# Two-layer hybrid transformer: gMLP, gated linear attention, softmax attention, gated MLP

A Trainium2 kernel in Tile, and a series of changes to it. Each change is traced through the code, then its result is given.

The kernel runs two layers over 512 input tokens and 256 context tokens, kept feature-major as eight 128-partition tiles. Each layer builds a normalised, modulated `h` split into two F32R parts, runs a gMLP, a gated linear attention and a softmax attention branch, merges them, projects, and ends with a gated MLP. TensorE forms most large products as three matmuls per k and column range in `mm3`, accumulating in the "big" PSUM tiles, while ScalarE and VectorE split operands and evacuate results. The three merges are generators (`mga`, `mgc`, `mgb`) advanced by `drain` and `due` counts between the instructions of other branches, with partial sums carried through `spill` in DRAM. Data dependences between tiles are tracked and synchronised automatically, tagged pools hand out a slot at a tile's first write, and `tc.issue_after(pace[0].ins)` adds extra order for the `ada` work.

## The inputs

The reference program's inputs, by name, type and shape:

~~~text
x: float32 [1, 512, 1024]
c: float32 [1, 1024]
ctx: float32 [1, 256, 1024]
c_ctx: float32 [1024]
w_ada: float32 [2, 1024, 6144]
b_ada: float32 [2, 6144]
norm1_g: float32 [2, 1024]
norm2_g: float32 [2, 1024]
w_in: float32 [2, 1024, 6432]
q_norm_g: float32 [2, 64]
k_norm_g: float32 [2, 64]
gmlp_norm_g: float32 [2, 512]
w_spatial: float32 [2, 4, 128, 128]
b_spatial: float32 [2, 4, 128]
w_alpha2: float32 [2, 2, 16, 256]
b_alpha: float32 [2, 2, 256]
gla_norm_g: float32 [2, 512]
w_br_a: float32 [2, 512, 1024]
w_br_b: float32 [2, 512, 1024]
w_br_c: float32 [2, 512, 1024]
w_out: float32 [2, 1024, 1024]
w_ffn_up: float32 [2, 1024, 5632]
conv_w: float32 [2, 3, 5632]
conv_b: float32 [2, 5632]
w_ffn_down: float32 [2, 2816, 1024]
final_norm_g: float32 [1024]
~~~

## The kernel

This version passes the check below. Parts that the changes do not touch are left out, as marked.

~~~python
import math
from contextlib import ExitStack
import numpy as np
import concourse.bass as bass
import concourse.tile as tile
from concourse import mybir
from concourse._compat import with_exitstack
F32 = mybir.dt.float32
F32R = mybir.dt.float32r
I32 = mybir.dt.int32
AF = mybir.ActivationFunctionType
ALU = mybir.AluOpType
PSUM = bass.MemoryType.PSUM
P = 128
D = 1024
KT = 8
TX = 512
TC = 256
TA = TX + TC
EPS = 1e-6
HID = 2816
NH = HID // P
GELU_C = 0.7978845608028654
GELU_A = 0.044715
RS2 = 0.7071067811865476
SWAP = [(i + 16) % 32 for i in range(32)]
C_N1, C_N2, C_BADA, C_QG, C_QGP, C_KG, C_KGP, C_GMG, C_BAL, C_GLG, C_CW, C_CB = (
    0, 8, 16, 64, 65, 66, 67, 68, 72, 76, 80, 80 + 132)
C_LAYER = 80 + 132 + 44
C_FNG = 2 * C_LAYER
C_EPS = C_FNG + 8
C_EPS4 = C_EPS + 1
NCV = C_EPS + 2
FB_W = (416, 512, 256)
@with_exitstack
def hybrid_kernel(ctx: ExitStack, tc: tile.TileContext, A: dict, out: bass.AP):
    nc = tc.nc
    V, S, G, TE = nc.vector, nc.scalar, nc.gpsimd, nc.tensor
    cnt = [0]
    ph = ["init"]
    pace = [None, None]
    def opened(name, bufs=1, **kw):
        cm = tc.tile_pool(name=name, bufs=bufs, **kw)
        return cm, cm.__enter__()
    def close(cm):
        cm.__exit__(None, None, None)
    def T(pl, shape, tag, dt=F32, bufs=None):
        cnt[0] += 1
        return pl.tile(shape, dt, tag=tag, name=f"{ph[0]}__{tag}_{cnt[0]}", **({} if bufs is None else {"bufs": bufs}))
    cp = ctx.enter_context(tc.tile_pool(name="const", bufs=1))
    wp = ctx.enter_context(tc.tile_pool(name="w", bufs=1))
    tp = ctx.enter_context(tc.tile_pool(name="tmp", bufs=1))
    hp = ctx.enter_context(tc.tile_pool(name="h", bufs=1))
    def tmp(w=TA, dt=F32):
        return T(tp, [P, w], "t", dt, bufs=4)
    def ftmp(w=TA, dt=F32):
        return T(tp, [P, w], "f", dt, bufs=2)
    ident = T(cp, [P, P], "ident")
    G.dma_start(out=ident, in_=A["ident"])
    cv = T(cp, [P, NCV], "cv")
    G.dma_start(out=cv, in_=A["cvec"])
    ones = T(cp, [P, 3, P], "ones")
    G.dma_start(out=ones, in_=A["ones"])
    mods = [T(cp, [P, 48, 2], f"mods{l}") for l in range(2)]
    amod = T(cp, [P, 8, 2], "amod")
    def wload(src, n=D):
        raw = T(wp, [P, D], "wr", bufs=4)
        nc.sync.dma_start(out=raw[:, :n], in_=src)
        return raw
    def ada_load(pl, src, nb):
        w = T(pl, [P, D], "wa", bufs=nb)
        nc.sync.dma_start(out=w, in_=src)
        return w
    def ada_tile(pl, cond, l, j, nb=2):
        w = ada_load(pl, A["w_ada"][l, j], nb)
        for i in range(2):
            junk = T(pl, [P, D], "junk", dt=mybir.dt.bfloat16, bufs=1)
            V.scalar_tensor_tensor(junk, w, 1.0, cond[:, i, :], ALU.mult, ALU.mult, accum_out=mods[l][:, j, i:i + 1])
    def ada(pl, cond, l, chunks, nb=2):
        for ch in chunks:
            for kt in range(KT):
                old, ph[0] = ph[0], f"ada{l}"
                with tc.issue_after(pace[0].ins):
                    ada_tile(pl, cond, l, ch * 8 + kt, nb)
                    if kt == KT - 1:
                        ada_bias(l, ch)
                ph[0] = old
                yield
    def first_mod(psf, k):
        raw = ada_load(condp, A["w_ada0"][k], 6)
        ps = T(psf, [P, 512], "fb")
        for q in range(KT):
            TE.matmul(out=ps[0:2, 0:P], lhsT=condT[:, 0, q, :], rhs=raw[:, q * P:(q + 1) * P],
                      start=(q == 0), stop=(q == KT - 1))
        b = C_BADA
        m = mods[0]
        with ExitStack() if k == 0 else tc.issue_after(pace[0].ins):
            ada_tile(condp, cond, 0, 8 + k, 6)
        S.activation(m[:, 8 + k, :], m[:, 8 + k, :], AF.Identity, bias=cv[:, b + 8 + k:b + 9 + k])
        V.scalar_tensor_tensor(amod[:, k, :], m[:, 8 + k, :], 1.0, cv[:, C_N1 + k:C_N1 + k + 1].to_broadcast([P, 2]),
                               ALU.add, ALU.mult)
        shr = T(xin, [2, P], "shr", bufs=2)
        S.copy(out=shr, in_=ps[0:2, 0:P])
        yield
        TE.transpose(ps[:, 256:258], shr, ident[0:2, 0:2])
        S.activation(m[:, k, :], ps[:, 256:258], AF.Identity, bias=cv[:, b + k:b + k + 1])
        yield
    def ada_bias(l, ch):
        c0 = l * C_LAYER + C_BADA + ch * 8
        m = mods[l][:, ch * 8:ch * 8 + 8, :]
        V.tensor_tensor(out=m, in0=m, in1=cv[:, c0:c0 + 8].unsqueeze(2).to_broadcast([P, 8, 2]), op=ALU.add)
    def drain(gen, n=None):
        while n is None or n > 0:
            if next(gen, "end") == "end":
                return
            if n is not None:
                n -= 1
    def ranges(W):
        return [(0, 0, TX)] if W == TX else [(0, 0, TX), (1, TX, TA)]
    def colmm(ps, lhsT, rhs, W):
        for _, a, b in ranges(W):
            TE.matmul(out=ps[:, a:b], lhsT=lhsT, rhs=rhs[:, a:b], start=True, stop=True)
    def rstd_of(ps, n):
        y0 = tmp()
        S.activation(y0[:, :n], ps, AF.Abs_reciprocal_sqrt, bias=cv[:, C_EPS:C_EPS + 1])
        y2 = tmp()
        S.activation(y2[:, :n], y0[:, :n], AF.Square, scale=RS2)
        V.scalar_tensor_tensor(y2[:, :n], ps, EPS, y2[:, :n], ALU.add, ALU.mult)
        V.scalar_tensor_tensor(y0[:, :n], y2[:, :n], 1.5, y0[:, :n], ALU.subtract, ALU.mult, reverse0=True)
        return y0
    def acc_sq(ss, first, x):
        n = x.shape[-1]
        if first:
            S.activation(ss[:, :n], x, AF.Square)
        else:
            sq = tmp()
            S.activation(sq[:, :n], x, AF.Square)
            V.tensor_tensor(out=ss[:, :n], in0=ss[:, :n], in1=sq[:, :n], op=ALU.add)
    def norm_r(ss, n, psb, tag):
        ps = T(psb, [P, 512], tag)
        TE.matmul(out=ps[:, :n], lhsT=ones[:, 0, :], rhs=ss[:, :n], start=True, stop=True)
        return rstd_of(ps[:, :n], n)
    def htiles():
        return ([T(hp, [P, TA], "hh", F32R, bufs=8) for _ in range(KT)],
                [T(hp, [P, TA], "hl", F32R, bufs=8) for _ in range(KT)])
    def set_amod(l, gcol, scale_ch):
        c = l * C_LAYER + gcol
        V.scalar_tensor_tensor(amod, mods[l][:, scale_ch * 8:scale_ch * 8 + 8, :], 1.0,
                               cv[:, c:c + 8].unsqueeze(2).to_broadcast([P, 8, 2]), ALU.add, ALU.mult)
    def h_tile(l, x, k, rg, r, shift_ch, h):
        i, a, b = rg
        n = b - a
        t = tmp()
        sh = mods[l][:, shift_ch * 8 + k, i:i + 1]
        hi, lo = h[0][k][:, a:b], h[1][k][:, a:b]
        V.scalar_tensor_tensor(t[:, :n], x[:, a:b], amod[:, k, i:i + 1], r[:, :n], ALU.mult, ALU.mult)
        S.activation(hi, t[:, :n], AF.Identity, bias=sh)
        return V.scalar_tensor_tensor(lo, t[:, :n], sh, hi.bitcast(F32), ALU.add, ALU.subtract)
    def split(hi, lo, src):
        S.copy(out=hi, in_=src)
        return V.tensor_tensor(out=lo, in0=src, in1=hi.bitcast(F32), op=ALU.subtract)
    def wsplit(raw, n):
        wh = T(wp, [P, 512], "wh", F32R, bufs=4)
        wl = T(wp, [P, 512], "wl", F32R, bufs=4)
        pace[1] = split(wh[:, :n], wl[:, :n], raw)
        return wh, wl
    def wsplits(raw, K, keep=None):
        if keep is not None:
            hi, lo = [T(*keep[:3], F32R, bufs=keep[3])[:, :K * P] for _ in range(2)]
            cuts = [(a, min(a + 512, K * P)) for a in range(0, K * P, 512)]
            for a, b in cuts:
                split(hi[:, a:b], lo[:, a:b], raw[:, a:b])
            return [(hi[:, a:b], lo[:, a:b]) for a, b in cuts]
        return [wsplit(raw[:, k0 * P:min(k0 + 4, K) * P], min(4, K - k0) * P) for k0 in range(0, K, 4)]
    def mm3(ps, w, k, K, hi, lo, rg):
        c = (k % 4) * P
        a_h, a_l = w[k // 4][0][:, c:c + P], w[k // 4][1][:, c:c + P]
        f, e = (k == 0), (k == K - 1)
        for _, a, b in rg:
            TE.matmul(out=ps[:, a:b], lhsT=a_h, rhs=hi[k][:, a:b], start=f, stop=False)
            TE.matmul(out=ps[:, a:b], lhsT=a_h, rhs=lo[k][:, a:b], start=False, stop=False)
        for _, a, b in rg:
            TE.matmul(out=ps[:, a:b], lhsT=a_l, rhs=hi[k][:, a:b], start=False, stop=e)
    def mtile_g(psb, raw, K, hi, lo, rg):
        ps = T(psb, [P, 1024], "big")
        if isinstance(rg, int):
            rg = ranges(rg)
        w = wsplits(raw, K)
        for k in range(K):
            mm3(ps, w, k, K, hi, lo, rg)
            if k % 2 == 1 and k < K - 1:
                yield
        return ps
    def mtile(*a):
        g = mtile_g(*a)
        while True:
            try:
                next(g)
            except StopIteration as e:
                return e.value
    def gelu2(dst, ps, t):
        S.activation(t, ps, AF.Square)
        V.scalar_tensor_tensor(t, t, 1.0 / GELU_A, ps, ALU.add, ALU.mult)
        S.activation(t, t, AF.Tanh, scale=GELU_C * GELU_A)
        V.scalar_tensor_tensor(dst, t, 1.0, ps, ALU.add, ALU.mult)
    spill, xsp = A["spill"], A["xsp"]
    ph[0] = "start"
    cond_cm, condp = opened("cond0")
    x_cm, xin = opened("xin")
    condT = T(xin, [P, 2, KT, 2], "condT")
# ... lines 211 to 218 left out
    S.activation(warm, condT[:, 1, 0, :], AF.Abs_reciprocal_sqrt)
    V.scalar_tensor_tensor(condT[:, 0], condT[:, 1], 1.0, condT[:, 0], ALU.add, ALU.mult)
    V.tensor_scalar(out=condT[:, 0], in0=condT[:, 0], scalar1=0.5, scalar2=None, op0=ALU.mult)
    h = htiles()
    psf_cm, psf = opened("psf0", bufs=8, space=PSUM)
    ss = T(xin, [P, TA], "ss")
    for k in range(KT):
        acc_sq(ss, k == 0, xres[k])
    cond = T(condp, [P, 2, D], "cond")
    onef = T(xin, [P, P], "onef")
    G.memset(onef, 1.0)
    for i in range(2):
        for q0 in (0, 4):
            pc = T(psf, [P, 512], "fb")
            for q in range(q0, q0 + 4):
                dg = T(xin, [P, P], "dg", bufs=8)
                V.tensor_scalar(out=dg, in0=ident, scalar1=condT[:, 0, q, i:i + 1], scalar2=None, op0=ALU.mult)
                TE.matmul(out=pc[:, (q - q0) * P:(q - q0 + 1) * P], lhsT=onef, rhs=dg, start=True, stop=True)
            S.copy(out=cond[:, i, q0 * P:(q0 + 4) * P], in_=pc)
    rr = []
    for l in range(2):
        W = TA if l == 0 else TX
# ... lines 241 to 244 left out
        def h_next(k, rg):
            return h_tile(l, xres[k], k, rg, rr[rg[0]], 0, h)
# ... lines 247 to 257 left out
        def v_part(tok):
            t = tmp()
            gelu2(v2[tok], v2[tok], t[:, :512])
            for g in range(4):
                j = ftmp()
                S.activation(j[:, :P], v2[tok][:, g * P:(g + 1) * P], AF.Square,
                             accum_out=ssv[:, tok * 4 + g:tok * 4 + g + 1])
# ... lines 265 to 350 left out
        def ytile():
            return T(yp, [P, W], "y", F32R, bufs=12), T(yp, [P, W], "y", F32R, bufs=12)
# ... lines 353 to 367 left out
        def gla_decay(pair):
            ep, em, dcs = [], [], []
            for hd in (2 * pair, 2 * pair + 1):
                pz = T(psb, [P, 1024], "big")
                colmm(pz, w2[:, hd, :], a1T, TA)
                ba = cv[:, lc + C_BAL + hd:lc + C_BAL + hd + 1]
                e_ = T(gp, [P, TA], "E+", bufs=3)
                z_ = T(gp, [P, TA], "E-", bufs=3)
                S.activation(e_, pz[:, :TA], AF.Abs, bias=ba)
                V.tensor_scalar(out=z_, in0=pz[:, :TA], scalar1=ba, scalar2=0.0, op0=ALU.add, op1=ALU.min)
                S.activation(e_, e_, AF.Exp, scale=-1.0)
                ep.append(e_)
                em.append(z_)
            for z_, e_ in zip(em, ep):
                S.activation(e_, e_, AF.Ln, bias=1.0)
            for z_, e_ in zip(em, ep):
                V.tensor_tensor(out=z_, in0=z_, in1=e_, op=ALU.subtract)
                V.tensor_tensor_scan(z_[0:64], smask[0:64], z_[0:64], 0.0, ALU.mult, ALU.add)
                V.tensor_tensor_scan(z_[64:128, ::-1], smask[64:128], z_[64:128, ::-1], 0.0, ALU.mult, ALU.add)
                S.activation(e_, z_, AF.Exp, scale=1.0 / 16)
                S.activation(z_, z_, AF.Exp, scale=-1.0 / 16)
                dec = T(gp, [P, 12], "dec", bufs=4)
                e3 = e_.rearrange("p (c j) -> p c j", j=64)
                V.tensor_copy(out=dec[0:64], in_=e3[0:64, :, 63])
                V.tensor_copy(out=dec[64:128], in_=e3[64:128, :, 0])
                dcs.append(dec)
            return ep, em, dcs
# ... lines 395 to 398 left out
        n4 = ntx * 4
        V.tensor_scalar(out=ssv[:, :n4], in0=ssv[:, :n4], scalar1=1.0 / P, scalar2=4 * EPS, op0=ALU.mult, op1=ALU.add)
        S.activation(rv[:, :n4], ssv[:, :n4], AF.Abs_reciprocal_sqrt)
        S.activation(rw[:, :n4], rv[:, :n4], AF.Square, scale=RS2)
        V.tensor_tensor(out=rw[:, :n4], in0=rw[:, :n4], in1=ssv[:, :n4], op=ALU.mult)
        V.scalar_tensor_tensor(rv[:, :n4], rw[:, :n4], 1.5, rv[:, :n4], ALU.subtract, ALU.mult, reverse0=True)
        for tk in range(ntx):
            V.tensor_tensor(out=v2[tk].rearrange("p (g c) -> p g c", c=P), in0=v2[tk].rearrange("p (g c) -> p g c", c=P),
                            in1=rv[:, tk * 4:tk * 4 + 4].unsqueeze(2).to_broadcast([P, 4, P]), op=ALU.mult)
        ya_h, ya_l = [], []
        def gmlp_u(g):
            pu = mtile(psb, wload(A["w_u"][l, g]), KT, hh, hl, W)
            u2 = tmp()
            t = tmp()
            gelu2(u2[:, :W], pu[:, :W], t[:, :W])
            return u2
        def gmlp_f(g, u2):
            pf = T(psb, [P, 1024], "big")
            for tk in range(ntx):
                TE.matmul(out=pf[:, tk * P:(tk + 1) * P], lhsT=v2[tk][:, g * P:(g + 1) * P], rhs=wsp[:, g, :],
                          start=True, stop=True)
            f = ftmp()
            V.scalar_tensor_tensor(f[:, :W].rearrange("p (n i) -> p n i", i=P), pf[:, :W].rearrange("p (n i) -> p n i", i=P),
                                   cv[:, lc + C_GMG + g:lc + C_GMG + g + 1],
                                   bsp[:, g, :].unsqueeze(1).to_broadcast([P, ntx, P]), ALU.mult, ALU.add)
            V.scalar_tensor_tensor(f[:, :W], f[:, :W], 0.5, u2[:, :W], ALU.mult, ALU.mult)
            hi, lo = ytile()
            split(hi, lo, f[:, :W])
            ya_h.append(hi)
            ya_l.append(lo)
        prev = None
        for g in range(4):
            u2 = gmlp_u(g)
            if prev is not None:
                gmlp_f(g - 1, prev)
            prev = u2
        gmlp_f(3, prev)
        close(al_cm)
        def merge(name, step, gate, yh, yl, mo):
            for m in range(8):
                old, ph[0] = ph[0], f"L{l}{name}"
                pg = yield from mtile_g(psb, wload(A["w_g"][l, gate * 8 + m]), KT, hh, hl, W)
                ph[0] = f"L{l}{name}"
                th = ftmp()
                S.activation(th[:, :W], pg[:, :W], AF.Tanh, scale=0.5)
                ph[0] = old
                yield
                old, ph[0] = ph[0], f"L{l}{name}"
                if m % 2 == 0:
                    raw = wload(A["w_br"][l, gate * 4 + m // 2])
                if len(mo) > 3:
                    drain(*mo[3])
                py = mtile(psb, raw[:, (m % 2) * 512:(m % 2 + 1) * 512], 4, yh, yl, W)
                pace[0] = V.scalar_tensor_tensor(th[:, :W], th[:, :W], 1.0, py[:, :W], ALU.add, ALU.mult)
                if step > 0:
                    pv = T(mo[0], [P, W], "pv", bufs=1)
                    nc.sync.dma_start(out=pv[:, :W], in_=spill[m, :, :W])
                    V.tensor_tensor(out=th[:, :W], in0=th[:, :W], in1=pv[:, :W], op=ALU.add)
                if step < 2:
                    nc.sync.dma_start(out=spill[m, :, :W], in_=th[:, :W])
                else:
                    hi = T(mo[0], [P, W], "m", F32R, bufs=16)
                    lo = T(mo[0], [P, W], "m", F32R, bufs=16)
                    S.activation(hi, th[:, :W], AF.Identity, scale=0.5)
                    V.scalar_tensor_tensor(lo, th[:, :W], 0.5, hi.bitcast(F32), ALU.mult, ALU.subtract)
                    mo[1].append(hi)
                    mo[2].append(lo)
                ph[0] = old
                yield
        fill = merge("mga", 0, 0, ya_h, ya_l, () if l == 0 else (None, None, None, (ada1, 1)))
        ph[0] = f"L{l}gla"
        gb_cm, gb = opened("glb%d" % l, side="right")
# ... lines 471 to 475 left out
        def gla_pair(pair, dk):
            ep, em, dcs = dk
            pq = mtile(psb, wload(A["w_gq"][l, pair]), KT, hh, hl, W)
            qin, kin = ep, em
            for i in range(2):
                for d in range(2):
                    q_ = ep[i][d * 64:d * 64 + 64, :W]
                    V.scalar_tensor_tensor(q_, pq[i * 64:i * 64 + 64, :W], 0.125, q_, ALU.mult, ALU.mult)
            pk = mtile(psb, wload(A["w_gk"][l, pair]), KT, hh, hl, TA)
            kst = []
            for i in range(2):
# ... lines 487 to 490 left out
                V.tensor_tensor(out=ks.rearrange("p (c j) -> p c j", j=64),
                                in0=kin[i].rearrange("p (c j) -> p c j", j=64),
                                in1=dcs[i].unsqueeze(2).to_broadcast([P, 12, 64]), op=ALU.mult)
                kst.append(ks)
            yield
            kt_, sl, am_ = [], [], [[], []]
            def attend(i):
                for t0, t1 in ((0, 4), (4, 6))[:len(ranges(W))]:
                    n_ = t1 - t0
                    for d in range(2):
                        pa = T(psm, [P, 512], "sm")
                        for tk in range(t0, t1):
                            a, b = tk * P, (tk + 1) * P
                            TE.matmul(out=pa[:, (tk - t0) * P:(tk - t0 + 1) * P],
                                      lhsT=kin[i][d * 64:d * 64 + 64, a:b], rhs=qin[i][d * 64:d * 64 + 64, a:b],
                                      start=True, stop=True)
                        V.copy_predicated(zb[d][:, :n_, :], amask[:, d, :].unsqueeze(1).to_broadcast([P, n_, P]),
                                          pa[:, :n_ * P].rearrange("p (t i) -> p t i", i=P))
                    am = T(gb, [P, n_, P], f"am{t0}", bufs=2)
                    V.tensor_tensor(out=am, in0=zb[0][:, :n_, :], in1=zb[1][:, :n_, :], op=ALU.add)
                    am_[i] += [am[:, j, :] for j in range(n_)]
            for i in range(2):
                pt = T(psb, [P, 1024], "big")
                for tk in range(6):
                    TE.transpose(pt[:, tk * P:(tk + 1) * P], kst[i][:, tk * P:(tk + 1) * P], ident)
# ... lines 516 to 522 left out
            attend(0)
            yield
            def useg(i, cs_):
                ho = (2 * pair + i) * P
                pu = []
                for par in range(2):
                    pb = T(psm, [P, 512], "sm")
                    for n_, c in enumerate(cs_[par::2]):
                        TE.matmul(out=pb[:, n_ * P:(n_ + 1) * P],
                                  lhsT=kt_[i][par * 64:par * 64 + 64, (c // 2) * P:(c // 2 + 1) * P],
                                  rhs=gv[c // 2][par * 64:par * 64 + 64, ho:ho + P], start=True, stop=True)
                    pu.append(pb)
                return pu
            def step(i, pu, c0, r0, c, cn):
                n_ = (c - c0) // 2
                V.scalar_tensor_tensor(sl[i][r0:r0 + 64, cn, :], sl[i][r0:r0 + 64, c, :], dcs[i][r0:r0 + 64, c:c + 1],
                                       pu[c % 2][r0:r0 + 64, n_ * P:(n_ + 1) * P], ALU.mult, ALU.add)
            def ctx_states(i):
                pu = useg(i, [8, 9, 10, 11])
                for c, cn, c_, cn_ in ((8, 9, 11, 10), (9, 10, 10, 9), (10, 11, 9, 8), (11, 0, 8, 7)):
                    step(i, pu, 8, 0, c, cn)
                    step(i, pu, 8, 64, c_, cn_)
            def x_states(i):
                pu = useg(i, list(range(8)))
                for j in range(7):
                    step(i, pu, 0, 0, j, j + 1)
                    step(i, pu, 0, 64, 7 - j, 6 - j)
            def outp(i):
                hd = 2 * pair + i
                ho = hd * P
                po = T(psb, [P, 1024], "big")
                for tk in range(ntx):
                    TE.matmul(out=po[:, tk * P:(tk + 1) * P], lhsT=gv[tk][:, ho:ho + P], rhs=am_[i][tk],
# ... lines 556 to 562 left out
                o_s = qin[i]
                V.tensor_scalar(out=o_s[:, :W], in0=po[:, :W], scalar1=cv[:, lc + C_GLG + hd:lc + C_GLG + hd + 1],
                                scalar2=None, op0=ALU.mult)
                return sq
            def onorm(i, sq):
                p2 = T(psb, [P, 1024], "big")
                colmm(p2, ones[:, 2, :], sq, W)
                r = rstd_of(p2[:, :W], W)
                V.tensor_tensor(out=qin[i][:, :W], in0=qin[i][:, :W], in1=r[:, :W], op=ALU.mult)
            def ogate(i):
                hd = 2 * pair + i
                pr = mtile(psb, wload(A["w_r"][l, hd]), KT, hh, hl, W)
                o_s, th = qin[i], kin[i]
                S.activation(th[:, :W], pr[:, :W], AF.Tanh, scale=0.5)
                V.scalar_tensor_tensor(th[:, :W], th[:, :W], 1.0, pr[:, :W], ALU.add, ALU.mult)
                V.scalar_tensor_tensor(o_s[:, :W], o_s[:, :W], 0.5, th[:, :W], ALU.mult, ALU.mult)
                hi, lo = ytile()
                split(hi, lo, o_s[:, :W])
                yc_h.append(hi)
                yc_l.append(lo)
            ctx_states(0)
            yield
            attend(1)
            x_states(0)
            yield
            ctx_states(1)
            yield
            sq0 = outp(0)
            x_states(1)
            yield
            sq1 = outp(1)
            onorm(0, sq0)
            yield
            onorm(1, sq1)
            ogate(0)
            ogate(1)
        for pair in range(2):
            dk = first if pair == 0 else gla_decay(1)
            if pair == 1:
                drain(fill, 3)
            for _ in gla_pair(pair, dk):
                drain(fill, 3)
        drain(fill)
        close(gla_cm)
        close(gb_cm)
        close(gv_cm)
        ph[0] = f"L{l}att"
        yb_h, yb_l = [], []
        att_cm, ap = opened("att%d" % l)
        pre_cm, pp = opened("attp%d" % l)
        cs = T(pp, [P, 2, TX], "cs")
        nc.sync.dma_start(out=cs, in_=A["cs"])
        def qk_rope(ps, W_, g, gp_):
            sq = tmp()
            S.activation(sq[:, :W_], ps[:, :W_], AF.Square)
            sh = tmp()
            V.stream_shuffle(sh[:, :TX], ps[:, :TX], SWAP)
            qn = T(pp, [P, TA], "qn", bufs=2)
            V.scalar_tensor_tensor(qn[:, :TX], ps[:, :TX], g, cs[:, 0, :], ALU.mult, ALU.mult)
            if W_ > TX:
                V.tensor_scalar(out=qn[:, TX:W_], in0=ps[:, TX:W_], scalar1=g, scalar2=None, op0=ALU.mult)
            V.scalar_tensor_tensor(sh[:, :TX], sh[:, :TX], gp_, cs[:, 1, :], ALU.mult, ALU.mult)
            V.tensor_tensor(out=qn[:, :TX], in0=qn[:, :TX], in1=sh[:, :TX], op=ALU.add)
            return qn, sq
        def qk_norm(qn, sq, W_):
            p2 = T(psb, [P, 1024], "big")
            colmm(p2, ones[:, 1, :], sq, W_)
            r = rstd_of(p2[:, :W_], W_)
            V.tensor_tensor(out=qn[:, :W_], in0=qn[:, :W_], in1=r[:, :W_], op=ALU.mult)
# ... lines 632 to 634 left out
        def kstack(kn):
            for i in range(2):
                kk, r = khh[i], slice(i * 64, i * 64 + 64)
                for d in range(2):
                    S.copy(out=kk[d * 64:d * 64 + 64], in_=kn[r])
                V.tensor_tensor(out=kl[r], in0=kn[r], in1=kk[r].bitcast(F32), op=ALU.subtract)
        def qstack(t, qn):
            for i in range(2):
                qs = T(ap, [P, W], "qs", F32R, bufs=8)
                r0, r1 = i * 64, 64 - i * 64
                S.copy(out=qs[r0:r0 + 64], in_=qn[r0:r0 + 64, :W])
                V.tensor_tensor(out=qs[r1:r1 + 64], in0=qn[r0:r0 + 64, :W], in1=qs[r0:r0 + 64].bitcast(F32),
                                op=ALU.subtract)
                qst[t, i] = qs
        fill = merge("mgc", 1, 2, yc_h, yc_l, (ap,))
        pend = None
        for t in range(-1, 4):
            if t < 0:
                ps = mtile(psb, wload(A["w_k"][l]), KT, hh, hl, TA)
                now = qk_rope(ps, TA, cv[:, lc + C_KG:lc + C_KG + 1], cv[:, lc + C_KGP:lc + C_KGP + 1])
            else:
                ps = mtile(psb, wload(A["w_q"][l, t]), KT, hh, hl, W)
                now = qk_rope(ps, W, qgs[:, 0:1], qgs[:, 1:2])
            if pend is not None:
                qk_norm(pend[0], pend[1], TA if t == 0 else W)
                if t == 0:
                    kstack(pend[0])
                else:
                    qstack(t - 1, pend[0])
            pend = now
        drain(fill, 4)
        qk_norm(pend[0], pend[1], W)
        qstack(3, pend[0])
        close(pre_cm)
        drain(fill, 4)
        run_cm, rp = opened("attr%d" % l)
        units = [(t, i, qt) for t in range(4) for i in range(2) for qt in range(ntx)]
        ys, prs, pts = {}, {}, {}
        def keys(qt):
            return [(0, TX), (TX, TA)] if qt < 4 else [(TX, TA)]
        def scores(u):
            t, i, qt = u
            r0, q0 = i * 64, qt * P
            kr = keys(qt)
            c0 = kr[0][0]
            qs = qst[t, i]
            ps = T(psb, [P, 1024], "big")
            for a, b in kr:
                TE.matmul(out=ps[:, a:b], lhsT=qs[:, q0:q0 + P], rhs=khh[i][:, a:b], start=True, stop=False)
                TE.matmul(out=ps[:, a:b], lhsT=qs[r0:r0 + 64, q0:q0 + P], rhs=kl[r0:r0 + 64, a:b], start=False, stop=True)
            st = T(rp, [P, 4], "st", bufs=4)
            V.reduce_max(out=st[:, 0:1], in_=ps[:, c0:TA], axis=mybir.AxisListType.X, negate=True)
            pr = T(rp, [P, TA], "pr", bufs=2)
            S.activation(pr[:, c0:TA], ps[:, c0:TA], AF.Exp, bias=st[:, 0:1], accum_out=st[:, 1:2])
            V.reciprocal(out=st[:, 2:3], in_=st[:, 1:2])
            V.tensor_scalar(out=pr[:, c0:TA], in0=pr[:, c0:TA], scalar1=st[:, 2:3], scalar2=None, op0=ALU.mult)
            prs[u] = pr
        def turn(u):
            t, i, qt = u
            k0, qq = keys(qt)[0][0] // P, qt % 2
            if qq == 0:
                pts[t, i, qt // 2] = (T(rp, [P, 6, 256], "pt", F32R, bufs=4), T(rp, [P, 6, 256], "pt", F32R, bufs=4))
            pth, ptl = pts[t, i, qt // 2]
            pr = prs.pop(u)
            for ka in range(k0, 6, 3) if k0 == 0 else (k0,):
                kb = min(ka + 3, 6)
                pt = T(psm, [P, 512], "sm")
                for kt in range(ka, kb):
                    TE.transpose(pt[:, (kt - ka) * P:(kt - ka + 1) * P], pr[:, kt * P:(kt + 1) * P], ident)
                src = pt[:, :(kb - ka) * P].rearrange("p (k q) -> p k q", q=P)
                split(pth[:, ka:kb, qq * P:(qq + 1) * P], ptl[:, ka:kb, qq * P:(qq + 1) * P], src)
        def weigh(u):
            t, i, qt = u
            qh = qt // 2
            k0 = keys(qt)[0][0] // P
            r0, r1 = i * 64, 64 - i * 64
            pth, ptl = pts.pop((t, i, qh))
            pv = T(psm, [P, 512], "sm")
            for kt in range(k0, 6):
                vv = vst[kt][:, i * P:(i + 1) * P]
                TE.matmul(out=pv[:, :256], lhsT=vv, rhs=pth[:, kt, :], start=(kt == k0), stop=False)
                TE.matmul(out=pv[:, :256], lhsT=vv, rhs=ptl[:, kt, :], start=False, stop=(kt == 5))
            if t not in ys:
                ys[t] = T(rp, [P, W], "yraw", bufs=1)
            y = ys[t]
            yo = T(rp, [P, 256], "yo", bufs=1)
            S.copy(out=yo[r0:r0 + 64], in_=pv[r1:r1 + 64, :256])
            V.tensor_tensor(out=y[r0:r0 + 64, qh * 256:qh * 256 + 256], in0=pv[r0:r0 + 64, :256],
                            in1=yo[r0:r0 + 64], op=ALU.add)
            if i == 1 and qt == ntx - 1:
                hi, lo = ytile()
                split(hi, lo, y)
                yb_h.append(hi)
                yb_l.append(lo)
        nu = len(units)
        due = 2.0
        mo = []
        fill_b = merge("mgb", 2, 1, yb_h, yb_l, mo)
        for s in range(nu + 4):
            if s < nu:
                scores(units[s])
            if 0 <= s - 2 < nu:
                turn(units[s - 2])
            if s < nu:
                due += 34 / nu
                while due >= 1.0:
                    if next(fill, "end") == "end":
                        drain(fill_b, 1)
                    due -= 1.0
            if 0 <= s - 4 < nu and units[s - 4][2] % 2 == 1:
                weigh(units[s - 4])
        drain(fill)
        close(run_cm)
        close(att_cm)
        close(vs_cm)
        if l == 0:
            cond_cm, condp = opened("cond1", side="right")
            cond = T(condp, [P, 2, D], "cond")
            nc.sync.dma_start(out=cond, in_=A["csp"][0].partition_broadcast(P))
            ada0 = ada(condp, cond, 0, (4, 3, 5))
            ada1 = ada(condp, cond, 1, (1, 0, 2, 4, 3, 5))
        ph[0] = f"L{l}mgb"
        mp_cm, mp = opened("m%d" % l, side="right")
        mh, ml = [], []
        mo += [mp, mh, ml, (ada0, 2) if l == 0 else (ada1, 1)]
        drain(fill_b)
        close(yp_cm)
        ph[0] = f"L{l}wo"
        x_cm, xpool = opened("x%d" % l)
        xm = [T(xpool, [P, W], "x", bufs=8) for _ in range(KT)]
# ... lines 765 to 767 left out
        def resid(m, ps, rg, gate_ch, x0):
            i, a, b = rg
            pace[0] = V.scalar_tensor_tensor(xm[m][:, a:b], ps[:, a:b], mods[l][:, gate_ch * 8 + m, i:i + 1], x0, ALU.mult, ALU.add)
        rr = []
        def two_parts(src, K, ah, al, done, ll, shift_ch, keep, nkeep, late):
# ... lines 773 to 776 left out
            for n_, rg in enumerate(rgs):
                for x_, m in enumerate(range(KT) if n_ == 0 else second):
                    if m in kept:
                        w, ps = kept.pop(m)
                    else:
                        w, ps = wsplits(wload(src(m), K * P), K, keep if n_ == 0 and m in extra else None), None
                    k0 = 0
                    if ps is not None:
                        k0 = K - 1
                    else:
                        ps = T(psb, [P, 1024], "big")
                    if late and n_ == 0 and m == 0:
                        w1, ps1 = wsplits(wload(src(1), K * P), K), T(psb, [P, 1024], "big")
                        for w_, p_ in ((w, ps), (w1, ps1)):
                            for k in range(K - 1):
# ... lines 792 to 794 left out
                    for k in range(k0, K):
                        mm3(ps, w, k, K, ah, al, [rg])
                    if n_ == 0 and (m >= 6 or m in extra):
                        kept[m] = w, None
                    done(n_, rg, m, ps)
                    acc_sq(sss[n_], x_ == 0, xm[m][:, rg[1]:rg[2]])
                    if n_ == 1 and x_ == 1:
                        rr[:] = [norm_r(sss[0], rgs[0][2] - rgs[0][1], psm, "sm")]
                    if n_ == 1 and x_ >= 4:
                        for k in (2 * x_ - 8, 2 * x_ - 7):
                            if ll is None:
# ... lines 806 to 809 left out
        def wo_done(n_, rg, m, ps):
            _, a, b = rg
            x0 = ftmp()
            nc.sync.dma_start(out=x0[:, a:b], in_=A["xc"][:, m, a:b] if l == 0 else xsp[m, :, a:b])
            resid(m, ps, rg, 2, x0[:, a:b])
# ... lines 815 to 822 left out
        def up_half(j, half, pu=None):
            jj = half * NH + j
            if pu is None:
                pu = mtile(psb, wload(A["w_up"][l, jj]), KT, h[0], h[1], W)
            ac = T(fp, [P, W], "ac", bufs=4)
            cwt = [cv[:, lc + C_CW + tap * 44 + jj:lc + C_CW + tap * 44 + jj + 1] for tap in range(3)]
            S.activation(ac, pu[:, :W], AF.Identity, bias=cv[:, lc + C_CB + jj:lc + C_CB + jj + 1], scale=cwt[1])
            for _, a, b in ranges(W):
                V.scalar_tensor_tensor(ac[:, a + 1:b], pu[:, a:b - 1], cwt[0], ac[:, a + 1:b], ALU.mult, ALU.add)
                pace[0] = V.scalar_tensor_tensor(ac[:, a:b - 1], pu[:, a + 1:b], cwt[2], ac[:, a:b - 1], ALU.mult, ALU.add)
            return ac
# ... lines 834 to 870 left out
            def final(rg, r, k):
                _, a, b = rg
                x_ = xm[k][:, a:b]
                V.scalar_tensor_tensor(x_, x_, cv[:, C_FNG + k:C_FNG + k + 1], r[:, :b - a], ALU.mult, ALU.mult)
                nc.sync.dma_start(out=out[:, k, a:b], in_=x_)
            def down_done(n_, rg, m, ps):
                resid(m, ps, rg, 5, xm[m][:, rg[1]:rg[2]])
                if l == 0 and n_ == 0:
                    nc.sync.dma_start(out=xsp[m], in_=xm[m][:, :TX])
# ... lines 880 to 904 left out
def _mt(w):
    L, K, M = w.shape
    return np.ascontiguousarray(
        w.reshape(L, K // P, P, M // P, P).transpose(0, 3, 2, 1, 4).reshape(L, M // P, P, K))
def _pc(v):
    return v.reshape(-1, P).T
def _layout(I):
    I = {k: np.asarray(v) for k, v in I.items()}
    L = 2
    f32 = np.float32
    A = {}
# ... lines 916 to 953 left out
    for l in range(L):
        cols += [_pc(I["norm1_g"][l]), _pc(I["norm2_g"][l]), _pc(I["b_ada"][l])]
        for n in ("q_norm_g", "k_norm_g"):
            g = I[n][l]
            cols += [np.tile(g, 2)[:, None], np.tile(g[sw], 2)[:, None]]
# ... lines 959 to 979 left out
    A["cs"] = np.ascontiguousarray(np.stack([np.tile(np.cos(ang), (2, 1)), np.tile(np.sin(ang) * sgn, (2, 1))],
# ... lines 981 to 986 left out
def kernel(**inputs):
# ... lines 988 to 991 left out
    A = {}
    for n, a in arrays.items():
        A[n] = nc.dram_tensor(n, a.shape, mybir.dt.from_np(a.dtype), kind="ExternalInput").ap()
    A["spill"] = nc.dram_tensor("spill", (KT, P, TA), F32, kind="Internal").ap()
    A["csp"] = nc.dram_tensor("csp", (1, 2, D), F32, kind="Internal").ap()
    A["xsp"] = nc.dram_tensor("xsp", (KT, P, TX), F32, kind="Internal").ap()
    o = nc.dram_tensor("outT", (P, KT, TX), F32, kind="ExternalOutput").ap()
# ... lines 999 to 1005 left out
~~~

## The check

Each version is built for the chip and then run in the instruction-level simulator with its race detector on. The run must end, and the outputs must be finite and agree with the reference within bounds. A version can fail by a data race (a PSUM bank conflict among them), a semaphore race, a deadlock, NaN or inf, wrong values, a read of memory that it has not written, or a refusal by the build. The simulator fills memory that was never written with NaN and refuses most reads of bytes that still belong to an earlier tile. Tile gives a tile its slot at its first write; tiles of one tag take their slots in the order in which the code first writes them, while other ready work may be reordered; a deadlock over slots is found when the kernel is built.

## Change 1, to the kernel above

~~~diff
--- before.py
+++ after.py
@@ -188,7 +188,7 @@
         w = wsplits(raw, K)
         for k in range(K):
             mm3(ps, w, k, K, hi, lo, rg)
-            if k % 2 == 1 and k < K - 1:
+            if k < K - 1:
                 yield
         return ps
     def mtile(*a):
@@ -448,7 +448,7 @@
                     raw = wload(A["w_br"][l, gate * 4 + m // 2])
                 if len(mo) > 3:
                     drain(*mo[3])
-                py = mtile(psb, raw[:, (m % 2) * 512:(m % 2 + 1) * 512], 4, yh, yl, W)
+                py = yield from mtile_g(psb, raw[:, (m % 2) * 512:(m % 2 + 1) * 512], 4, yh, yl, W)
                 pace[0] = V.scalar_tensor_tensor(th[:, :W], th[:, :W], 1.0, py[:, :W], ALU.add, ALU.mult)
                 if step > 0:
                     pv = T(mo[0], [P, W], "pv", bufs=1)
@@ -599,9 +599,9 @@
         for pair in range(2):
             dk = first if pair == 0 else gla_decay(1)
             if pair == 1:
-                drain(fill, 3)
+                drain(fill, 7)
             for _ in gla_pair(pair, dk):
-                drain(fill, 3)
+                drain(fill, 7)
         drain(fill)
         close(gla_cm)
         close(gb_cm)
@@ -662,11 +662,11 @@
                 else:
                     qstack(t - 1, pend[0])
             pend = now
-        drain(fill, 4)
+        drain(fill, 9)
         qk_norm(pend[0], pend[1], W)
         qstack(3, pend[0])
         close(pre_cm)
-        drain(fill, 4)
+        drain(fill, 9)
         run_cm, rp = opened("attr%d" % l)
         units = [(t, i, qt) for t in range(4) for i in range(2) for qt in range(ntx)]
         ys, prs, pts = {}, {}, {}
@@ -697,6 +697,8 @@
             pth, ptl = pts[t, i, qt // 2]
             pr = prs.pop(u)
             for ka in range(k0, 6, 3) if k0 == 0 else (k0,):
+                if ka == 3:
+                    more()
                 kb = min(ka + 3, 6)
                 pt = T(psm, [P, 512], "sm")
                 for kt in range(ka, kb):
@@ -727,22 +729,26 @@
                 yb_h.append(hi)
                 yb_l.append(lo)
         nu = len(units)
-        due = 2.0
+        due = [4.0]
         mo = []
         fill_b = merge("mgb", 2, 1, yb_h, yb_l, mo)
+        def more():
+            if due[0] >= 1.0:
+                if next(fill, "end") == "end":
+                    drain(fill_b, 1)
+                due[0] -= 1.0
         for s in range(nu + 4):
             if s < nu:
                 scores(units[s])
+                due[0] += 84.0 / nu
             if 0 <= s - 2 < nu:
                 turn(units[s - 2])
-            if s < nu:
-                due += 34 / nu
-                while due >= 1.0:
-                    if next(fill, "end") == "end":
-                        drain(fill_b, 1)
-                    due -= 1.0
+            more()
             if 0 <= s - 4 < nu and units[s - 4][2] % 2 == 1:
                 weigh(units[s - 4])
+                more()
+            while due[0] >= 2.0:
+                more()
         drain(fill)
         close(run_cm)
         close(att_cm)
~~~

The change makes `mtile_g` yield after every k but the last, passes on the yields of `merge`'s `py` product as well, and resizes the `drain` counts and the attention loop's `due` budget, now spent through `more()`. Two things are to be checked: whether `fill_b` stays short of its `len(mo) > 3` test until `mo` is filled, and whether tiles held across the new yields leave "big", "wh" and "f" slots obtainable.

Each m of `merge` now has 7 + 1 + 3 + 1 = 12 yields, so `fill` has 96; the two `drain(fill, 9)` calls leave 78. `due` starts at 4.0 and gains `84.0 / nu` for each of `nu` units, 88 steps, so `fill_b` receives 10. Step 8 stops at the `yield` after Tanh; step 9 evaluates `if len(mo) > 3:` while `mo` is `[]`, so m = 0 skips `drain(*mo[3])`.

A suspended product holds one "big", at most two of four "wh" slots and one `th` of two "f" slots, and its remaining `mm3` calls request none, so those slots come free.

In layer 0 the other seven m draw `(ada0, 2)`, 14 steps where 16 fill chunks 4 and 3. Chunk 4 gets eight tiles and chunk 3 six, so columns 30 and 31 of `mods[0]` are unwritten. `h_tile` reads `sh = mods[l][:, shift_ch * 8 + k, i:i + 1]`, and since chunks 0 and 1 are the first shift and scale and 2 and 5 the gates, chunk 3 is the shift of the gated MLP's `h`: at k = 6 it reads column 30, which no printed line fills before then.

Verdict: it reads memory that it has not written, or goes out of bounds.

Result: the version read memory that it had not written, or went out of bounds.

~~~text
RuntimeError: Attempt to read data for sbuf tensor init__mods0_4_75 (id: 9) accessed memory that's uninitialized
~~~

## Change 2, to the kernel above

~~~diff
--- before.py
+++ after.py
@@ -92,18 +92,17 @@
         for q in range(KT):
             TE.matmul(out=ps[0:2, 0:P], lhsT=condT[:, 0, q, :], rhs=raw[:, q * P:(q + 1) * P],
                       start=(q == 0), stop=(q == KT - 1))
+        ada_tile(condp, cond, 0, 8 + k, 6)
         b = C_BADA
         m = mods[0]
-        with ExitStack() if k == 0 else tc.issue_after(pace[0].ins):
-            ada_tile(condp, cond, 0, 8 + k, 6)
-        S.activation(m[:, 8 + k, :], m[:, 8 + k, :], AF.Identity, bias=cv[:, b + 8 + k:b + 9 + k])
+        V.tensor_tensor(out=m[:, 8 + k, :], in0=m[:, 8 + k, :], in1=cv[:, b + 8 + k:b + 9 + k].to_broadcast([P, 2]), op=ALU.add)
         V.scalar_tensor_tensor(amod[:, k, :], m[:, 8 + k, :], 1.0, cv[:, C_N1 + k:C_N1 + k + 1].to_broadcast([P, 2]),
                                ALU.add, ALU.mult)
         shr = T(xin, [2, P], "shr", bufs=2)
         S.copy(out=shr, in_=ps[0:2, 0:P])
         yield
         TE.transpose(ps[:, 256:258], shr, ident[0:2, 0:2])
-        S.activation(m[:, k, :], ps[:, 256:258], AF.Identity, bias=cv[:, b + k:b + k + 1])
+        V.tensor_tensor(out=m[:, k, :], in0=ps[:, 256:258], in1=cv[:, b + k:b + k + 1].to_broadcast([P, 2]), op=ALU.add)
         yield
     def ada_bias(l, ch):
         c0 = l * C_LAYER + C_BADA + ch * 8
~~~

The change traces `ada_tile` in `first_mod` without the `issue_after` edge and adds the two `b_ada` biases with `V.tensor_tensor` in place of `S.activation`. Two things are to be checked: whether the unpaced `ada_tile` work can take its "wa" and "junk" slots in any permitted order without a cycle, and whether the broadcast adds, in place on `m` and from PSUM `ps`, give the same `mods[0]` values after their producers.

Each `first_mod` takes two of six "wa" slots, `raw` and then the `w` of `ada_tile`, first written in code order. `raw` is read by eight matmuls into its own `ps`, `w` by two VectorE instructions that write `junk`. `junk` is only an output, so each write, once finished, frees the single slot for the next. `condT` and `cond` come from the inputs, so the instructions that read the oldest k's `raw` and `w` wait on nothing of a later k and pass its slots on. Dropping the edge removes extra order and adds no wait.

`accum_out` writes both columns of `m[:, 8 + k, :]`, and the add rewrites those same two elements before `amod` reads them, all tracked dependences. In the other add only `ps[:, 256:258]` lies in PSUM; the Trainium skill's page "PSUM — Partial Sum Buffer" allows one such input. It follows `TE.transpose`, which needs `shr`, copied out of `ps` first. The broadcast repeats one bias per partition, and Identity with a bias is the same fp32 sum, so `mods[0]` keeps its values.

Verdict: it passes the check.

Result: the version passed the check.

## Change 3, to the kernel above

~~~diff
--- before.py
+++ after.py
@@ -727,7 +727,7 @@
                 yb_h.append(hi)
                 yb_l.append(lo)
         nu = len(units)
-        due = 2.0
+        due = 0.0
         mo = []
         fill_b = merge("mgb", 2, 1, yb_h, yb_l, mo)
         for s in range(nu + 4):
@@ -736,7 +736,7 @@
             if 0 <= s - 2 < nu:
                 turn(units[s - 2])
             if s < nu:
-                due += 34 / nu
+                due += 36 / nu
                 while due >= 1.0:
                     if next(fill, "end") == "end":
                         drain(fill_b, 1)
~~~

The change starts the attention loop's `due` at 0 instead of 2 and adds 36 / `nu` per unit instead of 34 / `nu`, so that generator steps fall later in the loop. Two things are to be checked: whether `fill_b` is advanced no further than its last yield before `mo` and `yb_h` are used, and whether `fill` finishes its `spill` writes and `ap` tiles before `fill_b` and `close(att_cm)` depend on that.

In `merge` the K = 8 product yields at k = 1, 3 and 5 and two more yields follow, so each m has 5 and `fill` has 40. Two `drain(fill, 4)` calls leave 32. `due` sums to exactly 36, since `36 / nu` is 0.75 for 48 units and 1.125 for 32. So 32 steps go to `fill` and 4 to `fill_b`, whose fourth yield stands after the Tanh of `pg`. It rests ahead of `if len(mo) > 3:` and of the product over `yh`. `mo` is extended and the last `weigh` traced before `drain(fill_b)` resumes it.

In the loop `fill_b` is advanced only when `next(fill, "end")` returns `"end"`, first on step 33, so every `spill` write of `mgc` is traced earlier. `fill_b` reads `spill[m, :, :W]` into `pv` only after its `py`, inside `drain(fill_b)`, so the tracked dependence puts each read after its write. The `pv` tiles that `mgc` takes from `ap` are all used by step 32, and `drain(fill)` stands before `close(att_cm)`.

Verdict: it passes the check.

Result: the version passed the check.
